# A change to a kernel

A Trainium2 kernel in Tile. Each change is traced through the code before it is run; then its result is given, and at the end why.

## The inputs

From the reference program:

~~~python
D_MODEL = 2048
BATCH = 1
SEQ = 256
DEPTH = 2
CTX_LEN = 256
GRID_W = 64
D_MIX = D_MODEL
HEAD_DIM = 128
ATTN_W = D_MIX // 2
N_HEADS = ATTN_W // HEAD_DIM
N_KV_HEADS = 2
GQA_GROUP = N_HEADS // N_KV_HEADS
KV_W = N_KV_HEADS * HEAD_DIM
POOL_W = D_MIX // 4
POOL_WINDOWS = (2, 4, 8, 16)
POOL_GROUPS = len(POOL_WINDOWS)
POOL_GC = POOL_W // POOL_GROUPS
FOURIER_W = D_MIX - ATTN_W - POOL_W
FOURIER_GROUPS = 4
FOURIER_GC = FOURIER_W // FOURIER_GROUPS
OFF_Q = 0
OFF_K = OFF_Q + ATTN_W
OFF_V = OFF_K + KV_W
OFF_POOL = OFF_V + KV_W
OFF_FOURIER = OFF_POOL + POOL_W
OFF_GATE = OFF_FOURIER + FOURIER_W
IN_W = OFF_GATE + D_MIX
Q_BLOCK = 128
ROPE_THETA = 10000.0
AXIS_ROT = HEAD_DIM // 2
EPS = 1e-6
CHUNK = 64
N_EVEN = (DEPTH + 1) // 2
N_ODD = DEPTH // 2
ROPE_THETA_2 = 500000.0
NORM_EPS = 1e-5
A_HEADS = 8
A_HEAD_DIM = 128
A_ROPE_DIM = A_HEAD_DIM // 4
A_NOPE_DIM = A_HEAD_DIM - A_ROPE_DIM
A_V_DIM = 128
A_WIDTH = A_HEADS * A_V_DIM
A_Q_RANK = 512
A_KV_RANK = 256
def setup_inputs(seed=0):
    out = dict(first_inputs(seed))
    for name, value in second_inputs(seed + 1).items():
        if name != "x":
            out[name + "_2"] = value
    return out
def setup_inputs(seed=0):
    import zlib
    import numpy as np
    out = dict(_drawn_inputs(seed))
    spreads = {}
    factors = {'ctx': 2.764,
     'ada_b': 3.637,
     'norm_g': 4.535,
     'q_norm_g': 8.0,
     'k_norm_g': 8.0,
     'pool_scale': 6.022,
     'norm_xattn_2': 8.0,
     'norm_mem_2': 8.0,
     'final_norm_2': 8.079,
     'dsa_cq_norm_2': 3.866,
     'dsa_ckv_norm_2': 8.0,
     'dsa_kidx_norm_2': 3.577,
     'rwkv_w2_2': 3.572,
     'rwkv_a0_2': 3.548,
     'rwkv_k_k_2': 8.0,
     'rwkv_k_a_2': 6.28,
     'rwkv_ln_w_2': 6.966,
     'rwkv_ln_b_2': 7.308,
     's5_lam_re_2': 64.0,
     's5_lam_im_2': 22.056,
     's5_log_dt_2': 25.08,
     's5_b_re_2': 30.808,
     's5_b_im_2': 31.312,
     's5_c_re_2': 30.896,
     's5_c_im_2': 30.944,
     's5_b_glu_2': 39.678,
     'norm_ffn_2': 4.637}
    for name, (base, spread) in spreads.items():
        noise = np.random.default_rng([zlib.crc32(name.encode()), seed]).standard_normal(out[name].shape)
        drawn = base * np.exp(spread * noise) if base else spread * noise
        out[name] = jnp.asarray(drawn.astype(out[name].dtype))
    for name, factor in factors.items():
        out[name] = (out[name] * factor).astype(out[name].dtype)
    return out
~~~

## The kernel

This version passes the check below. Parts that the changes do not touch are left out, as marked.

~~~python
from collections import deque
from contextlib import ExitStack, contextmanager
from itertools import chain
from types import SimpleNamespace
import numpy as np
import concourse.bass as bass
import concourse.tile as tile
from concourse import mybir
F32 = mybir.dt.float32
F32R = mybir.dt.float32r
I32 = mybir.dt.int32
AF = mybir.ActivationFunctionType
# ... lines 13 to 16 left out
T = 256
D = 2048
KT = D // 128
# ... lines 20 to 23 left out
KB = 2
# ... lines 25 to 29 left out
HQ, K0, K1 = 3, 2, 4
# ... lines 31 to 157 left out
class Prog:
    def __init__(self, tc, a, o):
        self.tc, self.nc, self.a, self.o = tc, tc.nc, a, o
        self.bg = deque()
        self.credit = 0.0
        self.sub = 0.0
# ... lines 164 to 169 left out
    def pool(self, name, bufs=1, **kw):
# ... lines 171 to 177 left out
    def tick(self, n=1.0):
        self.credit += n
        while self.bg and self.credit >= 1:
            self.credit -= 1
            try:
                with self.tc.high_priority(offset=-self.bgp):
                    next(self.bg[0])
            except StopIteration:
                self.bg.popleft()
        if not self.bg:
            self.credit = 0.0
    def run(self, gen, rate=0.0):
        for _ in gen:
            self.tick(rate)
# ... lines 192 to 196 left out
    def step(self, gen, n, rate=0.0):
        for _ in range(n):
# ... lines 199 to 202 left out
    def col(self, key):
        o, n = _CO[key]
        return self.cols[:, o:o + n]
# ... lines 206 to 223 left out
    def acc(self, shape=(512,)):
        return self.ps.tile([128] + list(shape), F32, name="acc", bufs=4)
    def sm(self, shape=(512,)):
        return self.ps.tile([128] + list(shape), F32, name="sm", bufs=4)
    def held(self, op):
        if self.hold:
            self.tc.keep_in_program_order(op)
    def split(self, hi, lo, src):
# ... lines 232 to 249 stand in the diff
        t = p.tile([128, 2, KB, 512], F32R, name="w_first", tag=tag)
        w = p.tile([128, KB, 512], F32, name="w_raw")
        self.nc.sync.dma_start(w, W[r0:r0 + KB * 128, c0:c0 + 512].rearrange("(k p) c -> p k c", p=128))
        self.split(t[:, 0], t[:, 1], w)
        return t[:, 0], t[:, 1]
    def mm_t(self, accs, per, wh, wl, kk, cw, mt, xh, xl, start, stop):
        nc = self.nc
        nj = (cw + mt - 1) // mt
        for j in range(nj):
            m = min(mt, cw - mt * j)
            A = accs[j // per][:m, j % per]
            first, last = j % per == 0, (j % per == per - 1 or j == nj - 1)
            h, lo = wh[:, kk, mt * j:mt * j + m], wl[:, kk, mt * j:mt * j + m]
            nc.tensor.matmul(A, h, xh, start=(start and first), stop=False)
            nc.tensor.matmul(A, h, xl, start=False, stop=False)
            nc.tensor.matmul(A, lo, xh, start=False, stop=(stop and last))
    def mm_n(self, A, wh, wl, kk, cw, xh, xl, start, stop):
        nc = self.nc
        nc.tensor.matmul(A, xh, wh[:, kk, :cw], start=start, stop=False)
        nc.tensor.matmul(A, xl, wh[:, kk, :cw], start=False, stop=False)
        nc.tensor.matmul(A, xh, wl[:, kk, :cw], start=False, stop=stop)
    def dense_t(self, W, r0, nk, c0, ncols, X, ntok, evac, mt=128, cstep=512):
        per = 512 // ntok
        for cb in range(0, ncols, cstep):
            cw = min(cstep, ncols - cb)
            nj = (cw + mt - 1) // mt
            accs = [self.acc((per, ntok)) for _ in range((nj + per - 1) // per)]
            for k0 in range(0, nk, KB):
                n = min(KB, nk - k0)
# ... lines 279 to 286 stand in the diff
                    yield
            for b, A in enumerate(accs):
# ... lines 289 to 294 stand in the diff
            cw = min(512, ncols - cb)
            accs = {tb: (bank or self.acc)() for tb in tbs}
            for k0 in range(0, nk, KB):
                n = min(KB, nk - k0)
# ... lines 299 to 308 stand in the diff
                    yield
            for tb in tbs:
                evac(cb, tb, accs[tb][:, :cw])
# ... lines 312 to 314 left out
    def stat_add(self, st, src, g=None):
        nc = self.nc
        first = st["t"] is None
        if first:
            st["t"] = self.sqp.tile([128, 2, T], F32, name="sqacc", bufs=2)
        dst = st["t"] if first else self.sqp.tile([128, 2, T], F32, name="sqt", bufs=2)
        if g is None:
            nc.scalar.activation(dst, src, AF.Square)
        else:
            for i in range(2):
                nc.scalar.activation(dst[:, i], src[:, i], AF.Square, scale=g[:, i:i + 1])
        if not first:
            nc.vector.tensor_tensor(st["t"], st["t"], dst, op=ALU.add)
# ... lines 328 to 336 left out
    def bcast(self, cols, n):
        nc = self.nc
        bc = self.sm((512,))
        for b in range(n):
            nc.tensor.matmul(bc[:, b * 128:b * 128 + 128], cols[:, b:b + 1].to_broadcast([128, 128]), self.cst("ident"), start=b == 0, stop=b == n - 1)
        return bc
    def rstd_bc(self, st, eps, pair=True):
# ... lines 344 to 348 left out
        nc.vector.tensor_scalar(r[:, :n], ss[:, :n], 1.0 / D, eps, op0=ALU.mult, op1=ALU.add)
        self.pow_mhalf(r[:, :n], n)
        return self.bcast(r, n)[:, :n * 128]
    def scale_split(self, hl, src, g, p):
        nc = self.nc
        nc.scalar.mul(hl[:, 0], src, g)
        self.held(nc.vector.scalar_tensor_tensor(hl[:, 1], src, g, hl[:, 0].bitcast(F32), op0=ALU.mult, op1=ALU.subtract))
# ... lines 356 to 359 left out
    def scaled(self, x, g, p):
        hl = p.tile([128, KT, 2, T], F32R, name="hl")
        seen = set()
        def X(k):
# ... lines 364 to 385 stand in the diff
        acc = self.sm()
        c0 = part * D + cb * 512
        for k0 in range(0, KT, KB):
            w = self.raw(self.a["ada_w"][l], k0 * 128, KB, c0, 512, STAGS[k0 // KB % len(STAGS)])
            for kk in range(KB):
                k = k0 + kk
                j = k % 4
                nc.tensor.matmul(acc[32 * j:32 * j + 32], self.sc[:, k], w[:, kk], start=k < 4, stop=k >= KT - 4)
            yield
        sb = p.tile([128, 512], F32, name="ada_s", bufs=SBB)
        nc.scalar.copy(sb, acc)
# ... lines 397 to 399 left out
        cs = slice(part * 16 + 4 * cb, part * 16 + 4 * cb + 4)
        t5 = tp.rearrange("p q (j i) -> p q j i", j=4)
        for r in range(2):
            nc.vector.tensor_reduce(out[:, r, cs], t5[:, :, :, r], axis=AX.X, op=ALU.add)
        nc.vector.tensor_tensor(out[:, :, cs], out[:, :, cs], self.col(f"ada_b{l}")[:, cs].unsqueeze(1).to_broadcast([128, 2, 4]), op=ALU.add)
    def ada_slow(self, l, part, out, nr=2):
        nc = self.nc
        acc = self.sm()
        for cb in range(4):
            a = self.adp.tile([128, 2, 512], F32, name="ada_a", bufs=1) if nr == 2 else self.sqp.tile([128, 1, 512], F32, name="ada_c", tag="sqt", bufs=2)
            for k0 in range(0, KT, KB):
                w = self.raw(self.a["ada_w"][l], k0 * 128, KB, part * D + cb * 512, 512, "ada_raw" if nr == 2 else "wraw")
                for kk in range(KB):
                    k = k0 + kk
# ... lines 414 to 422 left out
        sb = self.wp.tile([128, KB, 512], F32, name="wraw", bufs=self.wraw)[:, 0]
# ... lines 424 to 427 left out
        cs = slice(part * 16, part * 16 + 16)
# ... lines 429 to 432 left out
    def attend_head(self, qT, kTs, vs, scale, out, p, bias=None):
        nc = self.nc
        nk = len(vs)
# ... lines 436 to 465 left out
        for kb in range(nk):
# ... lines 467 to 513 left out
        tb = p.tile([128, 2, 2, 2, 32], F32, name=name + "b")
# ... lines 515 to 545 left out
    def rope_nat(self, d1, d2, x1, x2, c, s, p):
        nc = self.nc
        sh = list(x1.shape)
        cb, sb = c.unsqueeze(1).to_broadcast(sh), s.unsqueeze(1).to_broadcast(sh)
# ... lines 550 to 579 left out
    def four_gen(self, l, nt, xtb, X, br, p):
        nc, a = self.nc, self.a
        us = []
        def evac(cb, tb, ps):
            if not us:
                us.append(p.tile([128, nt // 128, 512], F32, name="u", tag="u4" if l else "u"))
            nc.scalar.copy(us[0][:, tb], ps)
# ... lines 587 to 592 left out
        cw = p.tile([128, 4, 2, 128], F32, name="fourCW")
        for h in range(2):
            pc = self.sm((4, 128))
            nc.tensor.matmul(pc.rearrange("p a b -> p (a b)"), Fc[:, h], fw.rearrange("p a b -> p (a b)"), start=True, stop=True)
            nc.scalar.copy(cw[:, :, h], pc)
        yield from self.dense_n(a["w_in"][l], 0, KT, 2048, 512, X, xtb, evac, None if l else self.sm)
        u = us[0]
        for g in range(4):
            py = self.sm((512,))
            for r in range(nt // T):
# ... lines 603 to 607 left out
                for h in range(2):
                    nc.tensor.matmul(py[:, r * T:r * T + T], cw[:, g, h], fx[:, h], start=(r == 0 and h == 0), stop=(h == 1 and r == nt // T - 1))
            nc.scalar.copy(br[:, :, 12 + g], py[:, :nt].rearrange("p (r t) -> p r t", t=T))
            yield
    def layer1(self, l, xc, adac, st, st_out):
        nc, a = self.nc, self.a
        last = l == 1
        nt = T if last else 2 * T
        RATE = R1 if last else R0
        self.pbufs = 3 if last else 4
        W, WO = a["w_in"][l], a["w_out"][l]
        with ExitStack() as es:
            hp = es.enter_context(self.pool(f"hl{l}"))
            if last:
                br = es.enter_context(self.pool("br1")).tile([128, 1, KT, T], F32, name="br")
            else:
# ... lines 624 to 631 stand in the diff
                bc = p.tile([128, 2, T], F32, name="bc")
                def norms():
                    nc.scalar.copy(bc.rearrange("p a b -> p (a b)"), self.rstd_bc(st, 1e-6, pair=False))
                def gains(c):
                    for r in range(2):
                        nc.vector.scalar_tensor_tensor(A[:, r, c], adac[:, r, 16 + c.start:16 + c.stop], 1.0, self.col(f"norm_g{l}")[:, c], op0=ALU.add, op1=ALU.mult)
                def modulate(k, r):
                    t1 = p.tile([128, T], F32, name="nt", bufs=2 if last else 4)
                    nc.vector.tensor_tensor(t1, xc[:, r, k], bc[:, r], op=ALU.mult)
                    nc.scalar.activation(t1, t1, AF.Identity, scale=A[:, r, k:k + 1], bias=adac[:, r, k:k + 1])
                    s = slice(r * T, r * T + T)
                    self.split(hl[:, k, 0, s], hl[:, k, 1, s], t1)
                pg = self.pool_gen(l, nt, xtb, X, br, pp)
                if not last:
                    def scaled(cb):
                        if cb == 0:
                            norms()
                        gains(slice(4 * cb, 4 * cb + 4))
                        for k in range(4 * cb, 4 * cb + 4):
                            for r in range(2):
                                modulate(k, r)
                    adas = [self.ada(0, part, cb, adac, p) for cb in range(4) for part in range(2)]
# ... lines 654 to 690 left out
            with self.pool(f"at{l}") as p:
                if last:
                    self.bg.append(self.ada_slow(1, 2, self.adac1, 1))
                    self.sub = RATE
# ... lines 695 to 698 left out
                def kv_evac(cb, tb, ps):
                    nc.scalar.copy(vN[:, tb].rearrange("p a b -> p (a b)"), ps[:, 256:512])
                    late.append(self.qk_finish(ps[:, :256], 2, tb, f"k_norm_g{l}", ktab, kT, p))
                late = []
                def turns(gen, n):
                    self.step(gen, n, RATE)
                    while late:
                        late.pop(0)()
                        if late:
                            self.step(gen, 1, RATE)
                            n += 1
                    return n
                def gate_evac(c0):
                    def f(j, ps):
                        n = ps.shape[1]
                        sg = p.tile([128, 512], F32, name="sg", tag="att_P", bufs=self.pbufs)
                        nc.scalar.activation(sg, ps.rearrange("p a b -> p (a b)"), AF.Silu)
                        k = c0 // 128 + j
                        bv = br[:, 0, k:k + n] if last else br[:, :, k]
                        nc.vector.tensor_tensor(bv, bv, sg.rearrange("p (a b) -> p a b", a=2), op=ALU.mult)
# ... lines 719 to 725 stand in the diff
                    qd = self.dense_n(W, 0, KT, g * 512, 512, X, xtb,
                                      lambda cb, tb, ps: late.append(self.qk_finish(ps, 4, tb, f"q_norm_g{l}", qtab, qT, p)))
# ... lines 728 to 734 stand in the diff
                        if r == 0:
                            return self.attend_head(qT[:, h, :T], [kT[:, g]], [vN[:, b, g] for b in range(4)], HD ** -0.5, put, p)
                        return self.attend_head(qT[:, h, T:], [kT[:, g, T:]], [vN[:, b, g] for b in (2, 3)], HD ** -0.5, put, p)
                    nr = nt // T
                    for _ in self.pipeline(head(h, r) for h in range(4) for r in range(nr)):
                        m = min(n, 2 // nr + (nr == 1))
                        n -= m
                        self.step(gt, m, RATE)
                    self.run(gt, RATE)
            if last:
                self.flush()
            op = es.enter_context(self.pool(f"lo{l}"))
            mx = op.tile([128, KT, 2, T], F32R, name="mx") if last else hp.tile([128, KT, 2, 512], F32R, name="hl")
            for k in range(KT):
# ... lines 749 to 768 stand in the diff
        nc = self.nc
        st = self.stat()
        mT = self.a["memT"].rearrange("(k p) t -> p k t", p=128)
        for k in range(0, KT, 2):
            w = self.wp.tile([128, KB, 512], F32, name="wraw", bufs=self.wraw)[:, :, :T]
            nc.sync.dma_start(w, mT[:, k:k + 2])
            self.stat_add(st, w)
# ... lines 776 to 778 left out
        self.rstd_cols(ss[:, :2], D, 1e-5, self.mrc)
        nc.scalar.copy(self.mrb, self.bcast(self.mrc, 2)[:, :T])
        yield
    def rstd_cols(self, ss, n, eps, out):
        nc = self.nc
        nc.vector.tensor_scalar(out, ss, 1.0 / n, eps, op0=ALU.mult, op1=ALU.add)
        self.pow_mhalf(out, ss.shape[-1])
# ... lines 786 to 792 stand in the diff
        cap = dp.tile([128, 2, T], F32, name="cap")
        nc.scalar.dma_start(cap, a["k_cap"])
        sf = dp.tile([128, 1], I32, name="sf")
        nc.scalar.dma_start(sf, a["start_frame"].to_broadcast([128, 1]))
        pos = dp.tile([128, 2], F32, name="pos")
        ang = dp.tile([128, 2, 24], F32, name="ang")
        cs = dp.tile([128, 2, 2, 24], F32, name="cs")
        def positions():
# ... lines 801 to 805 left out
            self.sincos(f2(ang), 48, f2(cs[:, 1]), f2(cs[:, 0]), dp)
        cos_a, sin_a = cs[:, 0, :, :16], cs[:, 1, :, :16]
        cos_i, sin_i = cs[:, 0, :, 16:], cs[:, 1, :, 16:]
        ckvT = dp.tile([128, 2, 2, T], F32R, name="ckvT")
# ... lines 810 to 812 left out
        def to_T(src, n, g, out, tb):
# ... lines 814 to 817 left out
            nc.vector.tensor_tensor(t[:, :n], tp[:, :n], g.unsqueeze(2).to_broadcast([128, n, 128]), op=ALU.mult)
            s = slice(tb * 128, tb * 128 + 128)
            self.split(out[:, :n, 0, s], out[:, :n, 1, s], t[:, :n])
# ... lines 821 to 829 left out
        def kv_evac(cb, tb, ps):
# ... lines 831 to 839 left out
            to_T(n[:, :256], 2, self.col("ckv_g"), ckvT, tb)
            kk = dp.tile([128, 2, 2, 64], F32, name="kk")
# ... lines 842 to 845 left out
            self.rope_nat(kr[:, 96:112].unsqueeze(1), kr[:, 112:128].unsqueeze(1), kf[:, :16].unsqueeze(1), kf[:, 16:].unsqueeze(1), cos_a[:, tb], sin_a[:, tb], dp)
# ... lines 847 to 849 left out
            self.rope_nat(kk[:, 1, 0, 0:8].unsqueeze(1), kk[:, 1, 0, 8:16].unsqueeze(1), ki[:, 0:8].unsqueeze(1), ki[:, 8:16].unsqueeze(1), cos_i[:, tb], sin_i[:, tb], dp)
# ... lines 851 to 856 left out
            s = slice(tb * 128, tb * 128 + 128)
            nc.scalar.copy(kiT[:, s], tp[:, 1])
            nc.scalar.copy(Kf[96:128, :, s], tp[96:128, 0].unsqueeze(1).to_broadcast([32, 8, 128]))
        cq = self.dense_n(W, 0, KT, 0, 512, X, [0, 1], cq_evac, pre=[(wp, "cqT"), (wp, "qT")])
        self.step(cq, NS)
        factors()
        positions()
# ... lines 864 to 871 stand in the diff
            p3 = ps.rearrange("p (h d) -> p h d", h=8)
            nc.scalar.copy(q[:, :, 16:], p3[:, :, 16:])
            self.rope_nat(q[:, :, 0:8], q[:, :, 8:16], p3[:, :, 0:8], p3[:, :, 8:16], cos_i[:, tb], sin_i[:, tb], dp)
# ... lines 875 to 877 left out
            nc.scalar.copy(qiT[:, cb // 128:cb // 128 + 4, tb * 128:tb * 128 + 128], tp)
        self.step(fill, 3)
        self.run(self.dense_n(a["qidx_w"], 0, 4, 0, 1024, Xq, [0, 1], qi_evac))
        bias = dp.tile([128, 2, T], F32, name="bias")
        def uk_evac(j, ps):
            nc.scalar.copy(Kf[:96, j:j + ps.shape[1]], ps[:96])
        for tb in range(2):
            sc = dp.tile([128, T], F32, name="score", bufs=2)
            for i0 in range(0, 8, 2):
                lg = [self.sm((2, T)) for _ in range(2)]
# ... lines 888 to 890 left out
                for hh in range(2):
                    rl = dp.tile([128, 2, T], F32, name="rl", tag="big", bufs=2)
                    nc.scalar.activation(rl, lg[hh], AF.Relu)
# ... lines 894 to 911 left out
        def q_evac(cb, tb, ps):
# ... lines 913 to 919 left out
            nc.scalar.copy(qT[:, cb // 128:cb // 128 + 4, tb * 128:tb * 128 + 128], tp)
        self.run(self.dense_t(a["uk_w"], 0, 2, 0, 768, Xkv, T, uk_evac, mt=96, cstep=384))
        self.run(self.dense_n(a["uq_w"], 0, 4, 0, 1024, Xq, [0, 1], q_evac))
        vh = wp.tile([128, 2, 1024], F32, name="vh", tag="cqT")
        self.run(self.dense_n(a["uv_w"], 0, 2, 0, 1024, Xkv, [0, 1], lambda cb, tb, ps: nc.scalar.copy(vh[:, tb, cb:cb + 512], ps)))
        def head(h):
            def put(ov):
                self.split(ya[:, h, 0], ya[:, h, 1], ov)
            return self.attend_head(qT[:, h], [Kf[:, h]], [vh[:, b, h * 128:h * 128 + 128] for b in range(2)], A_SCALE, put, dp, bias=bias)
        for _ in self.pipeline(head(h) for h in range(8)):
            self.step(fill, 2)
    def shift_mix(self, ps, bc, mu, out, p, m=128):
        nc = self.nc
        n = ps.shape[1]
# ... lines 934 to 936 left out
        nc.vector.tensor_tensor(h[:m, :n, 1:], ps[:m], bc[:m].unsqueeze(1).to_broadcast([m, n, T]), op=ALU.mult)
# ... lines 938 to 940 left out
    def lora_gen(self, hl, bc, wa, gl, p):
        nc = self.nc
        mu = self.col("mu_lora")
        def lora_evac(j, ps):
            if j == 0:
# ... lines 946 to 952 stand in the diff
    def rkv_gen(self, hl, bc, g, rT, kT, vT, p):
        for t, key, c0 in ((kT, "mu_k", 1024), (rT, "mu_r", 0), (vT, "mu_v", 2048)):
# ... lines 955 to 961 stand in the diff
        for part in (((kT, "mu_k", 1024), (rT, "mu_r", 0)), ((vT, "mu_v", 2048),)):
            accs = [[self.acc((2, T)) for _ in range(2)] for _ in part]
            for k0 in range(0, KT, KB):
                hl = q.tile([128, KB, 2, T], F32R, name="mhl", bufs=2)
                for i in range(KB):
                    self.scale_split(hl[:, i], x[:, k0 + i], gn[:, k0 + i:k0 + i + 1], q)
                for A, (_, _, c0) in zip(accs, part):
                    wh, wl = self.weights(self.a["even_w_in_2"][0], k0 * 128, KB, 880 + c0 + 512 * g, 512)
                    for kk in range(KB):
                        k = k0 + kk
                        self.mm_t(A, 2, wh, wl, kk, 512, 128, hl[:, kk, 0], hl[:, kk, 1], k == 0, k == KT - 1)
                    yield
            for A, (t, key, _) in zip(accs, part):
                for i in range(2):
                    mu = self.col(key)[:, 4 * g + 2 * i:4 * g + 2 * i + 2]
                    self.shift_mix(A[i], bc, mu, lambda n, t=t, i=i: t[:, 2 * i + n], p)
# ... lines 978 to 998 left out
    def rwkv_prep(self, s, BKt, wa, p):
# ... lines 1000 to 1010 left out
        for tb in range(2):
# ... lines 1012 to 1033 left out
        for j in range(4):
            cs = slice(j * 128, j * 128 + 128)
# ... lines 1036 to 1065 left out
            kb = p.tile([128, 2, 2, 2, 64], F32, name="kbh", tag="lk", bufs=2)
# ... lines 1067 to 1095 left out
        for tb in range(2):
# ... lines 1097 to 1156 left out
        for tb in range(2):
# ... lines 1158 to 1237 left out
    def even(self, xc, st, kv, st_out):
        nc, a = self.nc, self.a
        x = xc[:, 1]
        WO = a["even_w_out_2"][0]
        with ExitStack() as es:
# ... lines 1243 to 1246 left out
            ya = yp.tile([128, 8, 2, T], F32R, name="ya", tag="ya")
# ... lines 1248 to 1251 left out
            rT = [xc[:, 0, 4 * g:4 * g + 4] for g in range(2)]
            kT = [xc[:, 0, 8 + 4 * g:12 + 4 * g] for g in range(2)]
            with self.pool("ehl") as hp, self.pool("rwd") as rp:
                hl = hp.tile([128, KT, 2, T], F32R, name="hl")
                g = hp.tile([128, KT], F32, name="g12")
                nc.vector.tensor_tensor(g, self.col("final_norm_g"), self.col("norm_mix0"), op=ALU.mult)
                bc1, bcf = (hp.tile([128, T], F32, name=n) for n in ("bc1", "bcf"))
                f = self.sqp.tile([128, 2], F32, name="rstd_f", bufs=1)
                for k in range(KT):
                    self.scale_split(hl[:, k], xc[:, 0, k], g[:, k:k + 1], None)
# ... lines 1262 to 1265 left out
                    nc.scalar.copy(bc2, b[:, T:])
                    nc.scalar.copy(bcf, self.bcast(f, 2)[:, :T])
                with self.pool("dsw") as wp, self.pool("dsa") as dp:
# ... lines 1269 to 1275 stand in the diff
                self.rwkv_room(s0, rp)
                BKt = bkt(0)
                with self.pool("rws") as q:
                    self.bg.append(self.rkv_stream(x, bc2, 1, rT[1], kT[1], vT[1], q, q))
                    self.fill_prep = FA[0]
                    with self.pool("rwa0") as p:
# ... lines 1282 to 1288 stand in the diff
                    self.fill_prep = FB[0]
                    with self.pool("rwa1") as p:
                        self.rwkv_prep(s1, BKt, wa, p)
                    with self.pool("rwb") as p:
# ... lines 1293 to 1296 left out
                        room = yp.tile([128, 8, 2, T], F32R, name="mem0", tag="ya")
                        self.bg.append(self.memkv(0, kv[0], kv[1], p, room, mkv))
                        self.hold = True
                        _, self.fill_inv, self.fill_seq = FB
# ... lines 1301 to 1309 left out
                            self.rwkv_fin(s, g2, gl)
                        mkv[0]()
# ... lines 1312 to 1318 stand in the diff
        r = self.sqp.tile([128, 4], F32, name="rstd_m", bufs=1)
        t = self.sqp.tile([128, 2], F32, name="rstd_t", bufs=1)
# ... lines 1321 to 1324 left out
        nc.vector.tensor_scalar(r[:, :2], ss[:, :2], 1.0 / D, 1e-6, op0=ALU.mult, op1=ALU.add)
# ... lines 1326 to 1328 left out
        nc.vector.tensor_scalar(r[:, 2:], t, 1.0 / D, 1e-5, op0=ALU.mult, op1=ALU.add)
# ... lines 1330 to 1332 left out
    def middle_norm(self, xc, bc):
        g = self.col("final_norm_g")
        for k in range(KT):
            self.nc.vector.scalar_tensor_tensor(xc[:, 1, k], xc[:, 0, k], g[:, k:k + 1], bc, op0=ALU.mult, op1=ALU.mult)
            if k % 4 == 3:
                yield
    def memkv(self, l, kT, vN, p, room=None, end=None):
        nc = self.nc
        ka = [self.acc((2, T)) for _ in range(2)]
        va = [self.acc() for _ in range(2)]
        for k0 in range(0, KT, KB):
            m = p.tile([128, KB, T], F32, name="mm", bufs=2)
            i = KB * (k0 // KB % 2)
            hl = p.tile([128, KB, 2, T], F32R, name="mhl", bufs=2) if room is None else room[:, i:i + KB]
# ... lines 1347 to 1349 left out
            for c0 in (0, 512):
                wh, wl = self.weights(self.a["xattn_wkv_2"][l], k0 * 128, KB, c0, 512)
                for kk in range(KB):
                    first, last = k0 + kk == 0, k0 + kk == KT - 1
                    if c0 == 0:
                        self.mm_t(ka, 2, wh, wl, kk, 512, 128, hl[:, kk, 0], hl[:, kk, 1], first, last)
                        continue
                    for tb in range(2):
                        s = slice(tb * 128, tb * 128 + 128)
                        self.mm_n(va[tb], wh, wl, kk, 512, hl[:, kk, 0, s], hl[:, kk, 1, s], first, last)
                if c0 == 0 or k0 + KB < KT:
                    yield
        def evac():
            for i in range(2):
                nc.vector.tensor_tensor(kT[:, 2 * i:2 * i + 2], ka[i], self.mrb.unsqueeze(1).to_broadcast([128, 2, T]), op=ALU.mult)
                nc.scalar.mul(vN[:, i], va[i], self.mrc[:, i:i + 1])
        if end is None:
            evac()
        else:
            end.append(evac)
        yield
    def xattn(self, l, x, kv, st, st_out):
        nc, a = self.nc, self.a
        kT, vN = kv
        with self.pool(f"xa{l}") as p:
            qT = p.tile([128, 4, T], F32, name="xqT")
            def q_evac(j, ps, r):
                nc.vector.tensor_tensor(qT[:, j:j + 2], ps, r.unsqueeze(1).to_broadcast([128, 2, T]), op=ALU.mult)
            self.run(self.dense_norm(a["xattn_wq_2"][l], 512, x, st, self.col(f"norm_xattn{l}"), p, q_evac))
            ol = p.tile([128, 4, 2, T], F32R, name="xol")
            def head(h):
                def put(ov):
                    self.split(ol[:, h, 0], ol[:, h, 1], ov)
# ... lines 1383 to 1420 stand in the diff
        n = x.shape[1]
        t = p.tile([128, 3, n], F32, name=name + "_t", tag="ex_t")
# ... lines 1423 to 1439 left out
        for i, v in enumerate((h, k)):
# ... lines 1441 to 1515 left out
    def s5_block(self, p, dr, pw, pr, fb, blk):
# ... lines 1517 to 1581 left out
        gt = p.tile([128, 8, 2, 128], F32, name="gt")
# ... lines 1583 to 1590 left out
    def odd(self, x, uT, dr, kv, st, st_out):
        nc, a = self.nc, self.a
        GD, HD, KD, UD = dr
        with self.pool("ohz") as hp, ExitStack() as es:
            up = es.enter_context(self.pool("ou"))
# ... lines 1596 to 1610 left out
            def v_gen():
                for blk in range(8):
                    gt = sp.tile([128, 8, 2, 128], F32, name="gts", tag="st", bufs=3)
# ... lines 1614 to 1658 left out
            zh = hp.tile([128, KT, 2, T], F32R, name="hl")
            def glu_gen():
                for k0 in range(0, KT, KB):
                    for cb in range(2):
                        wh, wl = self.weights(a["s5_w_glu"], k0 * 128, KB, cb * 512, 512)
# ... lines 1664 to 1678 left out
            accs = [[self.acc((2, T)) for _ in range(2)] for _ in range(2)]
            glu = glu_gen()
            for B in range(4):
# ... lines 1682 to 1708 left out
                zs = up.tile([128, 4, T], F32, name="zs", tag="zs", bufs=1)
                for hb in range(2):
# ... lines 1711 to 1713 left out
                    for q in range(4):
                        ts = slice(128 * hb, 128 * hb + 128)
                        v3 = lambda v: v.rearrange("p (t c) -> p t c", t=4)
                        nc.vector.scalar_tensor_tensor(v3(zs[:, q, ts]), v3(uT[:, 4 * B + q, ts]), self.col("s5_d")[:, 4 * B + q:4 * B + q + 1], pz[:, :, 32 * q:32 * q + 32], op0=ALU.mult, op1=ALU.add)
                zB = uT[:, 4 * B:4 * B + 4]
                nc.scalar.activation(zB, zs, AF.Gelu_apprx_tanh)
                self.split(zh[:, 4 * B:4 * B + 4, 0], zh[:, 4 * B:4 * B + 4, 1], zB)
                if B:
                    self.step(glu, 4)
            self.run(glu)
# ... lines 1724 to 1726 left out
            yh = p.tile([128, KT, 2, T], F32R, name="yh")
            def glu_evac(j, ps):
                n = ps.shape[1]
                sg = p.tile([128, 2, T], F32, name="osg", bufs=2)
                for i in range(n):
                    nc.scalar.activation(sg[:, i], ps[:, i], AF.Sigmoid, bias=self.col("s5_b_glu")[:, j + i:j + i + 1])
                nc.vector.tensor_tensor(zT[:, j:j + n], zT[:, j:j + n], sg[:, :n], op=ALU.mult)
                self.split(yh[:, j:j + n, 0], yh[:, j:j + n, 1], zT[:, j:j + n])
# ... lines 1735 to 1748 stand in the diff
    def body(self):
        nc, a, es = self.nc, self.a, self.es
        pool = lambda *r, **k: es.enter_context(self.pool(*r, **k))
# ... lines 1752 to 1756 left out
        self.ps = pool("ps", space=PSUM)
        self.sqp = pool("sqp")
        xc = pool("resid").tile([128, 2, KT, T], F32, name="xc")
# ... lines 1760 to 1762 left out
        self.wraw, self.wbuf = WR, WB
        with self.pool("w1") as self.wp, self.pool("b1") as p:
            st = self.first(xc, p)
        self.bgp = 1000
        self.wraw, self.wbuf = WR2, WB2
        self.wp = pool("w2")
        self.second(xc, st)
    def first(self, xc, p):
        nc, a = self.nc, self.a
        adac, self.adac1 = (p.tile([128, 2, 48], F32, name=f"adac{l}") for l in range(2))
        self.sc = p.tile([128, KT, 32], F32, name="sc")
        nc.vector.memset(self.sc, 0.0)
        for r, key in enumerate(("c", "c_ctx")):
            nc.scalar.activation(self.sc[:, :, r], self.col(key), AF.Silu)
        self.rows = p.tile([128, _NROW], F32, name="rows")
        self.consts1 = p.tile([128, _N1 - _N0], F32, name="consts1")
        st = self.stat()
# ... lines 1780 to 1804 left out
        st = out
# ... lines 1806 to 1876 left out
~~~

## The check

Each version is built for the chip and then run in the instruction-level simulator with its race detector on. The run must end, and the outputs must be finite and agree with the reference within bounds. A version can fail by a data race, a semaphore race, a deadlock, NaN or inf, wrong values, a read of memory that it has not written, or a refusal by the build. The simulator fills memory that was never written with NaN and refuses most reads of bytes that still belong to an earlier tile. Tile gives a tile its slot at its first write; tiles of one tag take their slots in the order in which the code first writes them, while other ready work may be reordered; a deadlock over slots is found when the kernel is built. The race detector takes semaphore waits and drains, with what follows from them, as order. Queue order serves between TensorE's matmuls and transposes, except in the row-tile case below; on another engine it does not order a compute instruction's write after an earlier compute instruction's read, whatever the distance. It also counts as data races, when nothing orders them, two engines on one PSUM bank and 32-partition quadrant, reads included; two matmuls from different row tiles of one tiling mode into one bank and quadrant; and two Pool instructions in which different Q7 cores both read or both write the same 16 partitions, the cores being counted from each operand's start partition. A wait on an engine's compute instruction covers its earlier compute instructions. Most reads of SBUF or PSUM bytes last written under another tensor's name are refused, padding included.

## Change 1, to the kernel above

~~~diff
--- before.py
+++ after.py
@@ -232,18 +232,18 @@
         nc = self.nc
         nc.scalar.copy(hi, src)
         self.held(nc.vector.tensor_tensor(lo, src, hi.bitcast(F32), op=ALU.subtract))
-    def raw(self, W, r0, nk, c0, ncols, tag="wraw"):
+    def raw(self, W, r0, nk, c0, ncols, tag="wraw", kb=KB):
         p, bufs = {"wraw": (self.wp, self.wraw), "wl": (self.wp, self.wbuf), "ada_raw": (self.adp, 2)}[tag]
-        w = p.tile([128, KB, 512], F32, name="wraw", tag=tag, bufs=bufs)
+        w = p.tile([128, kb, KB * 512 // kb], F32, name="wraw", tag=tag, bufs=bufs)
         self.nc.sync.dma_start(w[:, :nk, :ncols], W[r0:r0 + nk * 128, c0:c0 + ncols].rearrange("(k p) c -> p k c", p=128))
         return w
-    def weights(self, W, r0, nk, c0, ncols):
-        nc = self.nc
-        w = self.raw(W, r0, nk, c0, ncols)
+    def weights(self, W, r0, nk, c0, ncols, kb=KB):
+        nc = self.nc
+        w = self.raw(W, r0, nk, c0, ncols, kb=kb)
         self.turn = (self.turn + 1) % 3
         p, n = (self.wx, 1) if self.wx and self.turn == 0 else (self.wp, self.wbuf)
-        wh = p.tile([128, KB, 512], F32R, name="wh", bufs=n)
-        wl = p.tile([128, KB, 512], F32R, name="wl", bufs=n)
+        wh = p.tile([128, kb, KB * 512 // kb], F32R, name="wh", bufs=n)
+        wl = p.tile([128, kb, KB * 512 // kb], F32R, name="wl", bufs=n)
         self.split(wh[:, :nk, :ncols], wl[:, :nk, :ncols], w[:, :nk, :ncols])
         return wh, wl
     def weights_in(self, p, tag, W, r0, c0):
@@ -279,8 +279,8 @@
                 wh, wl = self.weights(W, r0 + k0 * 128, n, c0 + cb, cw)
                 for kk in range(n):
                     k = k0 + kk
-                    xh, xl = X(k)
-                    self.mm_t(accs, per, wh, wl, kk, cw, mt, xh, xl, k == 0, k == nk - 1)
+                    xp = X(k)
+                    self.mm_t(accs, per, wh, wl, kk, cw, mt, xp[:, 0], xp[:, 1], k == 0, k == nk - 1)
                     if kk == 0 and self.sub:
                         self.tick(self.sub)
                 if k0 + KB < nk:
@@ -289,6 +289,34 @@
                 j0 = b * per
                 evac(cb // mt + j0, A[:, :min(per, nj - j0)])
             yield
+    def dense_p(self, W, r0, nk, c0, ncols, X, evac):
+        nc = self.nc
+        kb = 2 * KB
+        for cb in range(0, ncols, 256):
+            accs = [self.acc((2, T)) for _ in range(2)]
+            for k0 in range(0, nk, kb):
+                wh, wl = self.weights(W, r0 + k0 * 128, kb, c0 + cb, 256, kb)
+                for kk in range(kb):
+                    k = k0 + kk
+                    xp = X(k)
+                    for j, A in enumerate(accs):
+                        cs = slice(128 * j, 128 * j + 128)
+                        nc.tensor.matmul(A, wh[:, kk, cs], xp, start=k == 0, stop=False)
+                        nc.tensor.matmul(A[:, 1], wl[:, kk, cs], xp[:, 0], start=False, stop=k == nk - 1)
+                    if kk == 1 and self.sub:
+                        self.tick(self.sub)
+                if k0 + kb < nk:
+                    yield
+            evac(cb // 128, accs)
+            yield
+    def joined(self, f, p, bufs=1):
+        def evac(j, accs):
+            s = p.tile([128, 2, T], F32, name="joined", bufs=bufs)
+            for i, A in enumerate(accs):
+                self.nc.scalar.copy(s[:, i], A[:, 1])
+                self.nc.vector.tensor_tensor(s[:, i], A[:, 0], s[:, i], op=ALU.add)
+            f(j, s)
+        return evac
     def dense_n(self, W, r0, nk, c0, ncols, X, tbs, evac, bank=None, pre=()):
         pre = list(pre)
         for cb in range(0, ncols, 512):
@@ -299,10 +327,10 @@
                 wh, wl = self.weights_in(*pre.pop(0), W, r0 + k0 * 128, c0 + cb) if pre else self.weights(W, r0 + k0 * 128, n, c0 + cb, cw)
                 for kk in range(n):
                     k = k0 + kk
-                    xh, xl = X(k)
+                    xp = X(k)
                     for tb in tbs:
                         s = slice(tb * 128, tb * 128 + 128)
-                        self.mm_n(accs[tb][:, :cw], wh, wl, kk, cw, xh[:, s], xl[:, s], k == 0, k == nk - 1)
+                        self.mm_n(accs[tb][:, :cw], wh, wl, kk, cw, xp[:, 0, s], xp[:, 1, s], k == 0, k == nk - 1)
                     if kk == 0 and self.sub:
                         self.tick(self.sub)
                 if k0 + KB < nk:
@@ -364,22 +392,23 @@
             if k not in seen:
                 seen.add(k)
                 self.scale_split(hl[:, k], x[:, k], g[:, k:k + 1], p)
-            return hl[:, k, 0], hl[:, k, 1]
+            return hl[:, k]
         return X
     def dense_norm(self, W, ncols, x, st, g, p, evac, rate=0.0):
         X = self.scaled(x, g, p)
         r = []
-        gen = self.dense_t(W, 0, KT, 0, ncols, X, T, lambda j, ps: evac(j, ps, r[0]))
+        gen = self.dense_p(W, 0, KT, 0, ncols, X, self.joined(lambda j, ps: evac(j, ps, r[0]), p))
         self.step(gen, 2, rate)
         r.append(self.rstd_tile(st, 1e-5, p))
         return gen
     def add_evac(self, x, st=None):
         nc = self.nc
-        def f(j, ps):
-            n = ps.shape[1]
-            nc.vector.tensor_tensor(x[:, j:j + n], ps, x[:, j:j + n], op=ALU.add)
+        def f(j, accs):
+            for h in range(2):
+                for i, A in enumerate(accs):
+                    nc.vector.tensor_tensor(x[:, j + i], A[:, h], x[:, j + i], op=ALU.add)
             if st is not None:
-                self.stat_add(st, x[:, j:j + n])
+                self.stat_add(st, x[:, j:j + 2])
         return f
     def ada(self, l, part, cb, out, p):
         nc = self.nc
@@ -624,8 +653,8 @@
                 br = xc
                 self.adp = es.enter_context(self.pool("adp"))
             hl = hp.tile([128, KT, 2, 512], F32R, name="hl")
-            X = lambda k: (hl[:, k, 0], hl[:, k, 1])
-            Xt = lambda k: (hl[:, k, 0, :nt], hl[:, k, 1, :nt])
+            X = lambda k: hl[:, k]
+            Xt = lambda k: hl[:, k, :, :nt]
             xtb = [0, 1] if last else [0, 1, 2, 3]
             with self.pool(f"pl{l}") as pp, self.pool(f"nrm{l}") as p:
                 A = p.tile([128, 2, 16], F32, name="adaA")
@@ -719,7 +748,10 @@
                     return f
                 def gates(*cs):
                     for c0 in cs:
-                        yield from self.dense_t(W, 0, KT, 2560 + c0, 512, Xt, nt, gate_evac(c0))
+                        if last:
+                            yield from self.dense_p(W, 0, KT, 2560 + c0, 512, Xt, self.joined(gate_evac(c0), p))
+                        else:
+                            yield from self.dense_t(W, 0, KT, 2560 + c0, 512, Xt, nt, gate_evac(c0))
                 self.run(self.dense_n(W, 0, KT, 1024, 512, X, [0, 1, 2, 3], kv_evac), RATE)
                 for g in range(2):
                     qT = p.tile([128, 4, nt], F32, name="qT")
@@ -728,7 +760,7 @@
                     turns(qd, K0)
                     self.run(qd, RATE)
                     gt = gates(1024, 1536) if g == 0 else gates(0, 512)
-                    n = 15 - turns(gt, K1)
+                    n = (11 if last and g else 15) - turns(gt, K1)
                     def head(h, r):
                         def put(ov):
                             nc.vector.tensor_copy(br[:, r, 4 * g + h], ov)
@@ -749,20 +781,20 @@
                 rt = lambda v: v.rearrange("p (r t) -> p r t", t=T)
                 self.split(rt(mx[:, k, 0, :nt]), rt(mx[:, k, 1, :nt]), br[:, :, k])
             def out_evac(j, ps):
-                n = ps.shape[1]
-                if not last:
-                    x0 = op.tile([128, 2, T], F32, name="x0", bufs=4)
-                    nc.gpsimd.dma_start(x0, a["xc0"][:, j * 128:j * 128 + 128].rearrange("r p t -> p r t"))
-                for i in range(n):
-                    for r in range(nt // T):
-                        xs = xc[:, r, j + i]
-                        nc.vector.scalar_tensor_tensor(xs, ps[:, i, r * T:r * T + T], adac[:, r, 32 + j + i:33 + j + i], xs if last else x0[:, r], op0=ALU.mult, op1=ALU.add)
-                if last:
-                    for s in st_out:
-                        self.stat_add(s, xc[:, 0, j:j + 2], self.col("final_norm_g")[:, j:j + 2] if s is st_out[1] else None)
-                else:
-                    self.stat_add(st_out, xc[:, :, j])
-            self.run(self.dense_t(WO, 0, KT, 0, D, lambda k: (mx[:, k, 0, :nt], mx[:, k, 1, :nt]), nt, out_evac), RATE)
+                x0 = op.tile([128, 2, T], F32, name="x0", bufs=4)
+                nc.gpsimd.dma_start(x0, a["xc0"][:, j * 128:j * 128 + 128].rearrange("r p t -> p r t"))
+                for r in range(2):
+                    nc.vector.scalar_tensor_tensor(xc[:, r, j], ps[:, 0, r * T:r * T + T], adac[:, r, 32 + j:33 + j], x0[:, r], op0=ALU.mult, op1=ALU.add)
+                self.stat_add(st_out, xc[:, :, j])
+            def out_evac_p(j, accs):
+                for h in range(2):
+                    for i, A in enumerate(accs):
+                        xs = xc[:, 0, j + i]
+                        nc.vector.scalar_tensor_tensor(xs, A[:, h], adac[:, 0, 32 + j + i:33 + j + i], xs, op0=ALU.mult, op1=ALU.add)
+                for s in st_out:
+                    self.stat_add(s, xc[:, 0, j:j + 2], self.col("final_norm_g")[:, j:j + 2] if s is st_out[1] else None)
+            Xm = lambda k: mx[:, k, :, :nt]
+            self.run(self.dense_p(WO, 0, KT, 0, D, Xm, out_evac_p) if last else self.dense_t(WO, 0, KT, 0, D, Xm, nt, out_evac), RATE)
             self.flush()
             self.sub = 0.0
     def mem_stat(self):
@@ -786,7 +818,7 @@
     def dsa(self, hl, f, factors, ya, dp, wp, fill):
         nc, a = self.nc, self.a
         W = a["even_w_in_2"][0]
-        X = lambda k: (hl[:, k, 0], hl[:, k, 1])
+        X = lambda k: hl[:, k]
         id_ = self.cst("ident")
         kidx_g = dp.tile([128, 64], F32, name="kidx_g")
         nc.scalar.dma_start(kidx_g, a["kidx_g"].to_broadcast([128, 64]))
@@ -864,8 +896,8 @@
         cqT = wp.tile([128, 4, 2, T], F32R, name="cqT", tag="cqT")
         self.run(cq)
         self.run(self.dense_n(W, 0, KT, 512, 368, X, [0, 1], kv_evac))
-        Xq = lambda k: (cqT[:, k, 0], cqT[:, k, 1])
-        Xkv = lambda k: (ckvT[:, k, 0], ckvT[:, k, 1])
+        Xq = lambda k: cqT[:, k]
+        Xkv = lambda k: ckvT[:, k]
         qiT = wp.tile([128, 8, T], F32, name="qiT", tag="qT")
         def qi_evac(cb, tb, ps):
             q = dp.tile([128, 8, 64], F32, name="qi", tag="big", bufs=2)
@@ -946,7 +978,7 @@
                 self.shift_mix(ps, bc, mu[:, 0:2], lambda i: (wa, gl[:, 0])[i], p)
             else:
                 self.shift_mix(ps, bc, mu[:, 2:3], lambda i: gl[:32, 1], p, m=32)
-        yield from self.dense_t(self.a["even_w_in_2"][0], 0, KT, 880 + 3072, 288, lambda k: (hl[:, k, 0], hl[:, k, 1]), T, lora_evac)
+        yield from self.dense_t(self.a["even_w_in_2"][0], 0, KT, 880 + 3072, 288, lambda k: hl[:, k], T, lora_evac)
         nc.scalar.activation(wa[:64], wa[:64], AF.Tanh)
         nc.scalar.activation(gl[:, 0], gl[:, 0], AF.Sigmoid)
         nc.scalar.activation(gl[:32, 1], gl[:32, 1], AF.Sigmoid)
@@ -955,7 +987,7 @@
             def evac(j, ps, t=t, key=key):
                 mu = self.col(key)[:, 4 * g + j:4 * g + j + ps.shape[1]]
                 self.shift_mix(ps, bc, mu, lambda i: t[:, j + i], p)
-            yield from self.dense_t(self.a["even_w_in_2"][0], 0, KT, 880 + c0 + 512 * g, 512, lambda k: (hl[:, k, 0], hl[:, k, 1]), T, evac)
+            yield from self.dense_p(self.a["even_w_in_2"][0], 0, KT, 880 + c0 + 512 * g, 512, lambda k: hl[:, k], self.joined(evac, p))
     def rkv_stream(self, x, bc, g, rT, kT, vT, p, q):
         nc = self.nc
         gn = self.col("norm_mix0")
@@ -1269,7 +1301,7 @@
                     fill = chain(self.middle_norm(xc, bc1), self.lora_gen(hl, bcf, wa, gl, rp), self.rkv_gen(hl, bcf, 0, rT[0], kT[0], vT[0], rp))
                     self.dsa(hl, f, factors, ya, dp, wp, fill)
                     self.run(fill)
-            Xa = lambda k: (ya[:, k, 0], ya[:, k, 1])
+            Xa = lambda k: ya[:, k]
             with self.pool("rw0") as rp:
                 bkt = lambda n: rp.tile([128, 2, 4, T], F32, name="BKt", tag="bkt")
                 s0 = self.rwkv_state(0, rT[0], kT[0], vT[0], rp)
@@ -1282,7 +1314,7 @@
                         self.rwkv_prep(s0, BKt, wa, p)
                     self.rwkv_mats(s0, BKt)
                     self.flush()
-                self.bg.append(self.dense_t(WO, 0, 8, 0, D, Xa, T, self.add_evac(x)))
+                self.bg.append(self.dense_p(WO, 0, 8, 0, D, Xa, self.add_evac(x)))
                 with self.pool("rw1") as rp1:
                     s1 = self.rwkv_state(1, rT[1], kT[1], vT[1], rp1)
                     BKt = bkt(1)
@@ -1312,7 +1344,7 @@
             yb = yp.tile([128, 8, 2, T], F32R, name="yb", tag="ya")
             for j in range(8):
                 self.split(yb[:, j, 0], yb[:, j, 1], xc[:, 0, 8 + j])
-            self.run(self.dense_t(WO, 1024, 8, 0, D, lambda k: (yb[:, k, 0], yb[:, k, 1]), T, self.add_evac(x, st_out)))
+            self.run(self.dense_p(WO, 1024, 8, 0, D, lambda k: yb[:, k], self.add_evac(x, st_out)))
     def middle_stats(self, st, f):
         nc = self.nc
         ss = self.sm((4,))
@@ -1383,38 +1415,29 @@
                 return self.attend_head(qT[:, h], [kT[:, h]], [vN[:, b, h * 128:h * 128 + 128] for b in range(2)], A_SCALE, put, p)
             for _ in self.pipeline(head(h) for h in range(4)):
                 pass
-            self.run(self.dense_t(a["xattn_wo_2"][l], 0, 4, 0, D, lambda k: (ol[:, k, 0], ol[:, k, 1]), T, self.add_evac(x, st_out)))
+            self.run(self.dense_p(a["xattn_wo_2"][l], 0, 4, 0, D, lambda k: ol[:, k], self.add_evac(x, st_out)))
     def ffn(self, l, x, st, st_out, rate=0.0):
         nc, a = self.nc, self.a
-        HT, NQ = 8, 8
+        HT, NQ = 16, 4
         with self.pool(f"ff{l}") as p:
             X = self.scaled(x, self.col(f"norm_ffn{l}"), p)
-            hid = [None] * NQ
             r2 = []
-            def up(q):
-                hid[q] = p.tile([128, HT, 2, T], F32R, name="hid", bufs=2)
-                def evac(j, ps):
-                    v = p.tile([128, 2, T], F32, name="ff_r", bufs=2)
-                    w = p.tile([128, 2, T], F32, name="ff_x", bufs=1)
-                    nc.scalar.activation(v, ps, AF.Relu)
-                    nc.vector.tensor_tensor(w, ps, r2[0].unsqueeze(1).to_broadcast([128, 2, T]), op=ALU.mult)
-                    nc.vector.tensor_tensor(v, v, w, op=ALU.mult)
-                    self.split(hid[q][:, j:j + 2, 0], hid[q][:, j:j + 2, 1], v)
-                gen = self.dense_t(a["ffn_up_2"][l], 0, KT, q * HT * 128, HT * 128, X, T, evac)
+            for q in range(NQ):
+                hid = p.tile([128, HT, 2, T], F32R, name="hid")
+                def evac(j, s):
+                    v = p.tile([128, 2, T], F32, name="ff_r")
+                    nc.scalar.activation(v, s, AF.Relu)
+                    nc.vector.tensor_tensor(s, s, r2[0].unsqueeze(1).to_broadcast([128, 2, T]), op=ALU.mult)
+                    nc.vector.tensor_tensor(v, v, s, op=ALU.mult)
+                    self.split(hid[:, j:j + 2, 0], hid[:, j:j + 2, 1], v)
+                gen = self.dense_p(a["ffn_up_2"][l], 0, KT, q * HT * 128, HT * 128, X, self.joined(evac, p))
                 if not r2:
                     self.step(gen, 2, rate)
                     r = self.rstd_tile(st, 1e-5, p)
                     nc.vector.tensor_tensor(r, r, r, op=ALU.mult)
                     r2.append(r)
                 self.run(gen, rate)
-            def down(q):
-                self.run(self.dense_t(a["ffn_down_2"][l], q * HT * 128, HT, 0, D, lambda k: (hid[q][:, k, 0], hid[q][:, k, 1]), T,
-                                      self.add_evac(x, st_out if q == NQ - 1 else None)), rate)
-            up(0)
-            for q in range(1, NQ):
-                up(q)
-                down(q - 1)
-            down(NQ - 1)
+                self.run(self.dense_p(a["ffn_down_2"][l], q * HT * 128, HT, 0, D, lambda k: hid[:, k], self.add_evac(x, st_out if q == NQ - 1 else None)), rate)
             self.flush()
     def exp_small(self, out, x, p, name):
         nc = self.nc
@@ -1735,14 +1758,14 @@
             for cb in range(2):
                 for i in range(2):
                     glu_evac(4 * cb + 2 * i, accs[cb][i])
-            self.run(self.dense_t(a["s5_w_glu"], 0, KT, 1024, 1024, lambda k: (zh[:, k, 0], zh[:, k, 1]), T, lambda j, ps: glu_evac(8 + j, ps)))
-            def out_evac(j, ps):
-                n = ps.shape[1]
-                for i in range(n):
-                    xv = x[:, j + i].rearrange("p (c t) -> p t c", t=8)
-                    nc.vector.tensor_tensor(xv, ps[:, i].rearrange("p (t c) -> p t c", t=8), xv, op=ALU.add)
-                self.stat_add(st_out, x[:, j:j + n])
-            self.run(self.dense_t(a["odd_w_out"], 0, KT, 0, D, lambda k: (yh[:, k, 0], yh[:, k, 1]), T, out_evac))
+            self.run(self.dense_p(a["s5_w_glu"], 0, KT, 1024, 1024, lambda k: zh[:, k], self.joined(lambda j, ps: glu_evac(8 + j, ps), p)))
+            def out_evac(j, accs):
+                for h in range(2):
+                    for i, A in enumerate(accs):
+                        xv = x[:, j + i].rearrange("p (c t) -> p t c", t=8)
+                        nc.vector.tensor_tensor(xv, A[:, h].rearrange("p (t c) -> p t c", t=8), xv, op=ALU.add)
+                self.stat_add(st_out, x[:, j:j + 2])
+            self.run(self.dense_p(a["odd_w_out"], 0, KT, 0, D, lambda k: yh[:, k], out_evac))
     def build(self):
         with ExitStack() as self.es:
             self.body()
~~~

### Trace

1. The diff, in order.
- `raw`/`weights`: new `kb`; tiles under tags `wraw`, `wh`, `wl` become `[128, kb, 1024//kb]`.
- `dense_t`, `dense_n`: `X(k)` returns one AP, sliced `xp[:, 0]`, `xp[:, 1]`.
- `dense_p` is new: two `acc` banks, 256 columns, four k tiles per weight load. `joined` is new: SBUF tile `joined`, 1 buf.
- `scaled`, `dense_norm`, `add_evac`: new forms.
- `layer1`: `X`, `Xt`, gates, the limit 11/15, the `out_evac` pair.
- `dsa`, `lora_gen`, `rkv_gen`, `Xa`, the WO and `yb` projections, `xattn`: AP lambdas, mostly `dense_p`.
- `ffn`: HT=16, NQ=4, one `hid`, `up` then `down` without overlap.
- `odd`: GLU second half and output through `dense_p`.

2. Weight tiles. `kb` is 2·KB = 4, so a tile is `[128, 4, 256]` F32, 4096 bytes per partition, against `[128, 2, 512]`, also 4096. Slots of `wraw`, `wh`, `wl` keep their size. The call passes nk=4, ncols=256, so the DMA and both halves of `split` fill the whole tile, and `wh[:, kk, cs]` with kk 0..3 and cs up to 256 reads only written bytes. Every `dense_p` has nk of 16, 8 or 4, so no tail chunk runs past the matrix. Column counts 512, 1024 and 2048 divide by 256.

3. Is the sum in `dense_p` right? For k=0, `matmul(A, wh, xp, start=True)` writes all 512 columns: A[:,0]=h·xh and A[:,1]=h·xl. Next `matmul(A[:, 1], wl, xp[:, 0], start=False)` adds lo·xh. The PSUM page says `first_mm` clears the bank's bits and then sets those written, so this second matmul finds its bits set and accumulates. At k=7 all add; at k=15 `stop` is on the last matmul. A[:,0]+A[:,1] holds the same three products as `mm_t`. A[:,0] has no `stop` of its own; the page says `last_mm` behaves as 0x0. Each j has its own tile of 2·256·4 = 2048 bytes, one bank, so one `start` cannot clear the other group. The moving width of 512 is at the limit.

4. Operand shapes. `hl[:, k]` is `[128, 2, 256]` for T-wide tiles. In layer 1's last call `hl` is 512 wide and `Xt` gives `hl[:, k, :, :256]`, two runs of 256 at step 512, still `[128, 2, 256]`, matching A. Partitions come from dim 0. `Xm` with last has `mx` of width T. In the other layer nt=512 goes to `dense_t`, where `xp[:, 0]` is `[128, 512]`. `kv_evac`'s `dense_n` over tb 0..3 uses `X`, the full 512. `four_gen` passes X to `dense_n`. `pool_gen`'s use of X stands in omitted lines.

5. `joined`. `scalar.copy(s[:, i], A[:, 1])`, then VectorE adds PSUM A[:,0] and SBUF s: one PSUM tensor input, as the page requires. Output s is SBUF. Is the read of one bank by ScalarE and then VectorE unordered? The add reads s, which the copy wrote, so Tile's semaphore on that true dependency puts the add after the copy on each bank. The next `joined` tile waits for the last reader of s.

6. `add_evac` adds A[:,0] then A[:,1] to each x tile: one PSUM input each. For j=0: x0+=, x1+=, then again for h=1. `stat_add(st, x[:, j:j+2])` follows both. `out_evac_p` likewise: x + g·A0, then + g·A1, with `adac[:, 0, 32+j+i]`. In `odd`, A[:, h] rearranged t=8 has 8·32 elements, as `ps[:, i]` had.

7. Statistics before evacuation. `dense_norm` steps the generator twice, then `r.append`. With nk=16 a column block is four steps: chunks 0, 4, 8 yield, and the fourth evacuates. After two steps no `r[0]` is needed. In `ffn`, q=0: the same, `r2` is filled before the first evac.

8. Gate order in layer 1: could a gate multiply `br` before the head writes it? For g=1, `gates(0, 512)` in `dense_p` takes 8 steps per 512 columns. Steps 4 and 8 gate k=0,1 and 2,3, heads finished in g=0. Step 12 gates k=4,5 and step 16 k=6,7, which g=1's `put` writes by `tensor_copy`. With a limit of 15, step 12 would fall among the heads; the new line `n = (11 if last and g else 15) - turns(gt, K1)` stops at step 11. `turns` starts with K1=4 and adds one per further late item, two for tb 0,1, so 5, leaving 6. Step 12 comes in `self.run(gt, RATE)`, after the pipeline. For g=0, k=8..15 are pool and Fourier outputs; Fourier writes `12 + g` in `four_gen`, whose driving lines are omitted, as are pool's. The non-last layer keeps `dense_t` and its evac at step 16.

9. Is there a slot cycle over `acc` there? `qd` leaves two items waiting in `late`. `gt` takes two, freed by its evac at step 4. The first late item runs, then step 5 writes two more; the gates' two slots are free. The Tile scheduler takes slots from a free pool, so nothing waits for the second late item. `sg` in `att_P` is one tile per evac, released by the multiply.

10. `ffn`. `hid` is `[128, 16, 2, 256]`, 32 KiB, in one slot, where two of 16 KiB stood. `ff_r` falls from 4 to 2 KiB and `joined` replaces `ff_x`: the pool goes from 39 to 37 KiB besides `hl`. For q=1 the first split into `hid` waits for q=0's down matmuls, which were written earlier and whose `acc` tiles come first in tag order; no cycle. The closure reads `hid` late, but `self.run(gen)` ends in the same trip. Columns q·2048 up to 8192 match 8·8·128. Does DVE overwrite s while ACT reads it? `Relu(v, s)` precedes `tensor_tensor(s, s, r2)`; Tile tracks that WAR with a semaphore. Step total is 4·32 + 4·32 = 256, as 8·16 + 8·16, so background ticks keep their count.

11. RWKV and background. `rkv_gen` gives `shift_mix` an SBUF `[128, 2, T]`; `ps.shape[1]` is 2, as before, and `t[:, j+i]` covers j=0,2. Part of `shift_mix` is left out. WO with nk=8 makes 2 steps per 256 columns, 16 in all, against 4·4=16, so the fill schedule does not move relative to `memkv`, which takes all four `acc`. A weight split made while `hold` is set depends only on work written earlier, so program order closes no loop.

12. Other AP users. `Xq`, `Xkv` serve `dense_n` and `dense_t` with mt=96, both new-style. `glu_evac(8 + j, s)` reads SBUF with bias columns; zT and `yh` slices are `[8+j, +2]`. `p` is in scope from `yh = p.tile`. Space: `at1`, `xa`, `rwd` and two pools of `odd` each gain 2 KiB; their totals cannot be formed from the printed lines.

13. Weighing. No fault was met. The riskiest new access is the gate multiply into `br[:, 0, 4:6]` at step 12, closed by the limit of 11. What stays open is the 2 KiB growth in pools whose totals are hidden, and the omitted parts of `shift_mix` and `pool_gen`. The forecast is that the version passes; if it fails, a space refusal at build is likeliest.

Verdict before the run: it passes the check (chance of passing: 82 in 100).

### Result

The version passed the check. It also gave the right result on a Trainium2 chip.

## Why change 1 passed

A near version read memory that it had not written, or went out of bounds:

~~~text
RuntimeError: Attempt to read data for sbuf tensor br_5682 (id: 778) accessed memory that's potentially conflicting with
  - wraw_5168 (line 237, 
~~~

From that version to this one:

~~~diff
--- before.py
+++ after.py
@@ -761,5 +761,5 @@
                     self.run(qd, RATE)
                     gt = gates(1024, 1536) if g == 0 else gates(0, 512)
-                    n = 15 - turns(gt, K1)
+                    n = (11 if last and g else 15) - turns(gt, K1)
                     def head(h, r):
                         def put(ov):
~~~

The fragile place is the gate multiply in the last layer at `g == 1`. `dense_p` evacuates every 256 columns, and with nk = 16 that is every fourth step. So `gates(0, 512)` multiplies `br[:, 0, k:k + n]` for k = 0 and 1, 2 and 3, 4 and 5, 6 and 7 at steps 4, 8, 12 and 16. Entries 0 to 3 were written by the heads of `g == 0`. Entries 4 to 7 come only from `put` in the heads of `g == 1`.

`turns(gt, K1)` spends 4 + 1 = 5 steps. The new limit leaves 11 − 5 = 6, spent 3 and 3, so the pipeline ends at step 11 at the latest. Step 12 is written in `self.run(gt, RATE)`, after every `put`.

The near version kept 15, leaving 10: 3, 3, 3, 1. Its third trip passes step 12. Its message refuses a read of `br` over bytes of an old `wraw` tile, which fits a fresh `br` from pool `br1` read before its `put`. The message does not name the entry; likely it is in 4 to 5. Only the limit differs between the versions. The deciding rule, that most reads of another tile's bytes are refused, comes from the check and the message; that step 12 falls among the heads comes from the code. That a `put` still stood behind it follows from the failure, since `pipeline` and most of `attend_head` are left out.

The trace in hindsight. Step 8 decided it: it placed the evacuation of k = 4, 5 at step 12, counted 5 steps in `turns`, and closed the risk with the limit of 11, which the near version's failure confirms. Step 9 rested on a guess about the slot scheduler, step 11 on one about `hold`. Steps 4, 8, 11 and 12 touched left-out lines: `pool_gen`, the driver of `four_gen`, `shift_mix` and the pool totals. The pass settles that the pools with the extra `joined` tile fit and that the build finds no slot cycle; the chip run separately gave the right result.

To carry over. When a change makes a generator evacuate smaller column blocks earlier, recount at which step each evacuation falls and compare it with every step limit that kept its reads behind another generator's writes.
